# A change to a kernel

A Trainium2 kernel in Tile for eight cores. Each change is traced through the code before it is run; then its result is given, and at the end why.

## The inputs

From the reference program:

~~~python
D_MODEL = 1024
BATCH = 1
SEQ = 1024
DEPTH = 2
HEAD_DIM = 64
A_HEADS = 6
A_NOPE = 64
A_ROPE = 32
A_V = 64
Q_LORA = 768
KV_LORA = 256
ROPE_THETA = 10000.0
B_HEADS = 6
DILATED_PATTERNS = ((128, 1), (512, 4), (2048, 16))
C_HEADS = 4
IDX_HEADS = 8
IDX_DIM = 64
TOPK_MAX = 256
Q_BLOCK = 128
A_WIDTH = A_HEADS * A_V
B_WIDTH = B_HEADS * HEAD_DIM
C_WIDTH = C_HEADS * HEAD_DIM
MIX_WIDTH = A_WIDTH + B_WIDTH + C_WIDTH
N_ALIBI = B_HEADS + C_HEADS
SPLIT_SIZES = (Q_LORA, KV_LORA, A_ROPE,
               B_WIDTH, B_WIDTH, B_WIDTH,
               C_WIDTH, C_WIDTH, C_WIDTH,
               IDX_HEADS * IDX_DIM, IDX_DIM, IDX_HEADS,
               MIX_WIDTH)
IN_WIDTH = sum(SPLIT_SIZES)
SPLIT_POINTS = [int(v) for v in np.cumsum(SPLIT_SIZES)[:-1]]
ALPHA = (2 * DEPTH) ** 0.25
BETA = (8 * DEPTH) ** -0.25
kernel_name = "hybrid_mla_dilated_dsa_deepnorm"
F32 = jnp.float32
_drawn_inputs = setup_float32
def setup_float32(seed: int = 0) -> dict:
    key = jax.random.key(0)
    ks = jax.random.split(key, 14)
    nrm = jax.random.normal
    return {
        "x": nrm(ks[0], (BATCH, SEQ, D_MODEL), F32),
        "c": nrm(ks[1], (BATCH, D_MODEL), F32),
        "w_ada": nrm(ks[2], (DEPTH, D_MODEL, 3 * D_MODEL), F32) * (0.1 * D_MODEL ** -0.5),
        "b_ada": nrm(ks[3], (DEPTH, 3 * D_MODEL), F32) * 0.02,
        "w_in": nrm(ks[4], (DEPTH, D_MODEL, IN_WIDTH), F32) * D_MODEL ** -0.5,
        "q_norm_g": 1.0 + 0.02 * nrm(ks[5], (DEPTH, Q_LORA), F32),
        "kv_norm_g": 1.0 + 0.02 * nrm(ks[6], (DEPTH, KV_LORA), F32),
        "w_uq": nrm(ks[7], (DEPTH, Q_LORA, A_HEADS * (A_NOPE + A_ROPE)), F32) * Q_LORA ** -0.5,
        "w_uk": nrm(ks[8], (DEPTH, KV_LORA, A_HEADS * A_NOPE), F32) * KV_LORA ** -0.5,
        "w_uv": nrm(ks[9], (DEPTH, KV_LORA, A_HEADS * A_V), F32) * KV_LORA ** -0.5,
        "w_out": nrm(ks[10], (DEPTH, MIX_WIDTH, D_MODEL), F32) * (BETA * MIX_WIDTH ** -0.5),
        "ln_g": 1.0 + 0.02 * nrm(ks[11], (DEPTH, D_MODEL), F32),
        "ln_b": 0.02 * nrm(ks[12], (DEPTH, D_MODEL), F32),
    }
def setup_float32(seed=0):
    import zlib
    import numpy as np
    out = dict(_drawn_inputs(seed))
    spreads = {}
    factors = {'b_ada': 6.647, 'q_norm_g': 8.0, 'kv_norm_g': 8.0, 'w_uq': 2.985, 'w_uk': 3.328}
    for name, (base, spread) in spreads.items():
        noise = np.random.default_rng([zlib.crc32(name.encode()), seed]).standard_normal(out[name].shape)
        drawn = base * np.exp(spread * noise) if base else spread * noise
        out[name] = __import__('jax').numpy.asarray(drawn.astype(out[name].dtype))
    for name, factor in factors.items():
        out[name] = (out[name] * factor).astype(out[name].dtype)
    return out
def setup_inputs():
    return {k: jnp.asarray(v).astype(jnp.bfloat16) for k, v in setup_float32(0).items()}
~~~

## The kernel

This version passes the check below. Parts that the changes do not touch are left out, as marked.

~~~python
import math
from contextlib import ExitStack
from concourse.libnrt import PhysicalAddress, get_dma_mask_from_physical, logical_to_physical_core_id
import numpy as np
import ml_dtypes
import concourse.bass as bass
from concourse import mybir
F32 = mybir.dt.float32
F16 = mybir.dt.float16
BF16 = mybir.dt.bfloat16
OP = mybir.AluOpType
ACTF = mybir.ActivationFunctionType
AX = mybir.AxisListType
ALPHA = 4.0 ** 0.25
ASC = 96.0 ** -0.5
SLOPES = [2.0 ** (-8.0 * i / 10) for i in range(1, 11)]
GROUPS = [list(range(8))]
NBIS = 6
def input_shard_spec():
    r8 = ("core_a", "core_b", "hbm")
    return {
        "x": (None, r8, None),
        "w_ada": (None, None, r8),
        "b_ada": (None, r8),
    }
def _tables():
    S = 1024
# ... lines 28 to 33 left out
    cm = np.where(dist >= 0, 0.0, -1e30).astype(ml_dtypes.bfloat16).reshape(8, 128, S)
    def btab(d, slope, neg):
        mult = ((d >= 0) & (d <= 128)) * 1.0 + ((d >= 0) & (d <= 512) & (d % 4 == 0)) + ((d >= 0) & (d % 16 == 0))
        return np.where(mult > 0, np.log(np.maximum(mult, 1)) - slope * d, neg)
# ... lines 38 to 58 left out
def kernel(tc, ins, outs):
# ... lines 60 to 70 left out
    with ExitStack() as st:
        cpool = st.enter_context(tc.sbuf_pool(name="const", bufs=1))
# ... lines 73 to 75 left out
        ap1 = st.enter_context(tc.sbuf_pool(name="act1", bufs=1))
        ap2 = st.enter_context(tc.sbuf_pool(name="act2", bufs=2))
# ... lines 78 to 82 left out
        mm = nc.tensor.matmul
        def S_tile():
            return psS.tile([128, 1024], F32, name="S", tag="S")
        def v3(t):
            return t[:].rearrange("p (a b) -> p a b", b=128)
        def T_tile(dt=F16, w=1024):
            return psT.tile([128, w], dt, name="T", tag="T")
        def M_tile():
            return psM.tile([128, 512], F32, name="M", tag="M")
        pe_only = [None]
        def pe_manual(on, also=()):
            if on:
                pe_only[0] = tc.manual_schedule(engines={mybir.EngineType.PE, *also})
                pe_only[0].__enter__()
            else:
                pe_only[0].__exit__(None, None, None)
        wz = cpool.tile([128, 128], BF16, name="wz")
        nc.vector.memset(wz[:], 0.0)
        def warm(n):
            w = M_tile()
            for _ in range(n):
                mm(v3(w), wz[:], wz[:].unsqueeze(1).to_broadcast([128, 4, 128]), start=True, stop=True)
        def core_slice(t):
            return t[bass.ds(pid, 1), :, :].rearrange("o p n -> (o p) n")
        vecb = cpool.tile([48, 128], BF16, name="vecb")
        nc.vector.memset(vecb[:], 0.0)
        idf = cpool.tile([128, 128], F32, name="idf")
        wada = [w1.tile([128, 8, 384], BF16, name="wada0", tag="wo")]
# ... lines 111 to 119 left out
        xb = ap1.tile([128, 1024], BF16, name="xb", tag="th")
        nc.sync.dma_start(out=xb[:], in_=ins["x"][0, :, :])
        CH = {
# ... lines 123 to 126 left out
        ORDER = ["x1", "x0", "ckv", "cq0", "cq1", "kb", "vb", "qb", "kc", "vc", "qc", "g0", "g1", "g2"]
        def after(tile_, src):
            if src is None:
                nc.gpsimd.memset(tile_, 0.0)
            else:
                nc.scalar.copy(tile_, src)
        def load_w(l, d=None, names=ORDER, gates={}):
            d = {} if d is None else d
            for n in names:
                c0, n_ = CH[n]
                w = wpool.tile([128, 8, 384], BF16, name="wc", tag="wc")
# ... lines 138 to 141 left out
                if n == "x0" and l == 0:
                    cs_ = cpool.tile([128, 32], F32, name="cs")
                    nc.sync.dma_start(out=cs_[:], in_=core_slice(t_cs))
                    d["cs"] = cs_
                if n == "ckv":
                    up = d["up"] = w1.tile([128, 10, 576], BF16, name="wup", tag="wup")
# ... lines 148 to 152 left out
                if n == "cq1":
# ... lines 154 to 156 left out
                    nc.sync.dma_start(out=up[:, 0:6, :], in_=ins["w_uq"][l].rearrange("(k p) n -> p k n", p=128))
            return d
        def load_w_late(l, d, gate):
            wo = w1.tile([128, 8, 1024], BF16, name="wo", tag="wo")
            after(wo[0:1, 0, 0:1], gate)
            nc.sync.dma_start(out=wo[:], in_=ins["w_out"][l].rearrange("(k p) n -> p k n", p=128))
            lng = w1.tile([128, 1024], BF16, name="lng", tag="lng")
            lnb = w1.tile([128, 1024], BF16, name="lnb", tag="lnb")
            after(lnb[0:1, 0:1], None)
            nc.sync.dma_start(out=lng[:], in_=ins["ln_g"][l:l + 1, :].to_broadcast([128, 1024]))
            nc.sync.dma_start(out=lnb[:], in_=ins["ln_b"][l:l + 1, :].to_broadcast([128, 1024]))
            d.update(wo=wo, lng=lng, lnb=lnb)
        idb = cpool.tile([128, 128], BF16, name="idb")
        nc.vector.tensor_copy(idb[:], idf[:])
        idh = cpool.tile([128, 128], F16, name="idh")
        nc.vector.tensor_copy(idh[:], idf[:])
        ones = cpool.tile([128, 128], F32, name="ones")
        nc.vector.memset(ones[:], 1.0)
        mhalf = cpool.tile([128, 1], F32, name="mhalf")
        nc.vector.memset(mhalf[:], -0.5)
        dsl = cpool.tile([128, 4, 128], F16, name="dsl")
        for h in range(4):
            nc.gpsimd.tensor_scalar(dsl[:, h, :], idf[:], SLOPES[6 + h], 0.0, OP.mult, OP.add)
        iot = cpool.tile([128, 8], F32, name="iot")
        for j in range(8):
            nc.gpsimd.memset(iot[:, j:j + 1], float(j))
        pe_manual(True)
        warm(7)
        vt = psT.tile([128, 48], BF16, name="vt", tag="T")
        nc.tensor.transpose(vt[:], vecb[:], idb[0:48, 0:48])
        vec = cpool.tile([128, 48], F32, name="vec")
        nc.vector.tensor_copy(vec[:], vt[:])
        sc_t = cpool.tile([128, 8], F32, name="sc_t")
# ... lines 190 to 192 left out
        sc2 = cpool.tile([128, 8, 2], F16, name="sc2")
        nc.vector.tensor_copy(sc2[:, :, 0], sc_t[:])
        nc.vector.tensor_sub(sc2[:, :, 1], sc_t[:], sc2[:, :, 0])
        def open_exchange(l):
            gi, gcv, K1, Q1, KQ, V = [gp.tile(sh_, F16, name=n_, tag=n_) for n_, sh_ in (
                ("gi", [128, 8, 128]), ("gcv", [128, 8, 512]), ("K1", [128, 8, 2, 128]), ("Q1", [128, 8, 2, 128]), ("KQ", [64, 8, 2, 128]), ("V", [128, 8, 128]))]
            ma = cpool.tile([128, 8, 3], F32, name="mod_all%d" % l)
            cm = tc.collective(replica_groups=GROUPS, shared_outs=[gi[:], gcv[:], K1[:], Q1[:], KQ[:], V[:], ma[:]], sems=7)
            return cm, cm.__enter__(), ma, (gi, gcv, K1, Q1, KQ, V)
        def calc_mod(l, cc, ma):
            pm = psM.tile([128, 3, 2], F32, name="pm", tag="M")
            for j in range(3):
                for k in range(8):
                    mm(pm[:, j, :], wada[l][:, k, j * 128:(j + 1) * 128], sc2[:, k, :], start=(k == 0), stop=(k == 7))
            me = cpool.tile([128, 3], F32, name="mod_me%d" % l)
            mt = cpool.tile([128, 3], F32, name="mod_t%d" % l)
            nc.vector.tensor_add(mt[:], pm[:, :, 0], vec[:, 8 + 3 * l:11 + 3 * l])
            nc.vector.tensor_add(me[:], mt[:], pm[:, :, 1])
            cc.remote_dma_broadcast_einops(ma[:], me[:], remote_sem=cc.sems[6], repeat="R p f -> S p R f")
            cc.wait_inc(cc.sems[6], 16, acquire=[ma[:]])
            m = cpool.tile([128, 24], F32, name="modc%d" % l)
            nc.vector.tensor_copy(m[:], ma[:].rearrange("p r j -> p (r j)"))
            nc.vector.tensor_scalar(m[:, 8:24], m[:, 8:24], 1.0, None, OP.add)
            if l == 1:
                t = cpool.tile([128, 8], F32, name="lnmod")
                nc.vector.tensor_mul(t[:], vec[:, 38:46], m[:, 8:16])
                nc.vector.tensor_add(m[:, 0:8], m[:, 0:8], t[:])
                nc.vector.tensor_mul(m[:, 8:16], m[:, 8:16], vec[:, 30:38])
            return m, me
        exch = [open_exchange(0), None]
        mod0, me0 = calc_mod(0, exch[0][1], exch[0][2])
        modc = [mod0, None]
        ax = ap1.tile([128, 1024], F32, name="ax", tag="ax")
        nc.gpsimd.tensor_scalar(ax[:], xb[:], ALPHA, 0.0, OP.mult, OP.add)
        xsrc = xb
        W = load_w(0, None, ORDER[:4], {"x0": me0[0:1, 0:1], "up": me0[0:1, 1:2], "ckv": me0[0:1, 2:3], "cq0": me0[0:1, 1:2]})
        cmA = cpool.tile([128, 1024], BF16, name="cmA")
        def load_tables(gate):
            after(cmA[0:1, 0:1], gate)
            nc.sync.dma_start(out=cmA[:], in_=core_slice(t_cm))
            after(tb1[0:1, 0:1], gate)
            nc.sync.dma_start(out=tb1[:], in_=core_slice(t_t1))
            nc.sync.dma_start(out=tb2[:], in_=core_slice(t_t2))
            nc.sync.dma_start(out=nd[:], in_=core_slice(t_nd))
            nc.sync.dma_start(out=fl[:], in_=core_slice(t_fl))
        fl = cpool.tile([128, 17 + 6 * NBIS], F32, name="fl")
        tb1 = cpool.tile([128, 1024], F32, name="tb1")
        tb2 = cpool.tile([128, 2560], F16, name="tb2")
        nd = cpool.tile([128, 1024], F16, name="nd")
        def rstd_of(ss, n, eps, tag, eng=nc.vector):
            r = sm.tile([128, 1], F32, name="r" + tag, tag="r" + tag)
            eng.tensor_scalar(r[:], ss, 1.0 / n, eps, OP.mult, OP.add)
            r2 = sm.tile([128, 1], F32, name="q" + tag, tag="q" + tag)
            nc.gpsimd.tensor_tensor(r2[:], r[:], mhalf[:], OP.pow)
            return r2
        mK1 = gp.tile([128, 8, 2, 128], F16, name="mK1", tag="mK1")
        mQ1 = gp.tile([128, 8, 2, 128], F16, name="mQ1", tag="mQ1")
        krp = ap1.tile([128, 1, 96], F16, name="krp", tag="krp")
        qrp = ap1.tile([128, 6, 96], F16, name="qrp", tag="qrp")
        qiz = cpool.tile([128, 8, 128], F16, name="qiz")
        qcz = cpool.tile([128, 4, 128], F16, name="qcz")
# ... lines 254 to 260 left out
        for l in range(2):
            full_lo = l == 0
            mc = modc[l]
            hf = ap2.tile([128, 8, 128], F32, name="hf", tag="Sm")
            hh = ap1.tile([128, 8, 128], F16, name="hh", tag="hh")
            hl = ap1.tile([128, 8, 128], BF16, name="hl", tag="hl")
            xtb = [psT.tile([128, 4, 128], BF16 if l == 0 else F32, name="xt", tag="T") for _ in range(2)]
            for k in range(8):
                nc.tensor.transpose(xtb[k // 4][:, k % 4, :], xsrc[:, k * 128:(k + 1) * 128], idb[:] if l == 0 else idf[:])
            if l == 0:
                warm(8)
            def hmod(dst, k):
                if k < 4:
                    nc.vector.tensor_scalar(dst[:, k, :], xtb[k // 4][:, k % 4, :], mc[:, 8 + k:9 + k], mc[:, k:k + 1], OP.mult, OP.add)
                else:
                    nc.scalar.activation(dst[:, k, :], xtb[k // 4][:, k % 4, :], ACTF.Identity, scale=mc[:, 8 + k:9 + k], bias=mc[:, k:k + 1])
            for k in range(8):
                hmod(hh, k)
            def low_part():
                for k in range(8):
                    hmod(hf, k)
                for k in range(2):
                    ks = slice(k * 4, k * 4 + 4)
                    (nc.vector if k == 0 else nc.gpsimd).tensor_tensor(hl[:, ks, :], hf[:, ks, :], hh[:, ks, :], OP.subtract)
            if l == 0:
                low_part()
            def gt_(shape, name, dt=F16):
                return gp.tile(shape, dt, name=name, tag=name)
# ... lines 289 to 291 left out
            mV = gt_([128, 8, 128], "mV")
            cc_cm, cc, _, (gi, gcv, K1, Q1, KQ, V) = exch[l]
            def row_proj(o, w, c0, n, lo=False):
                steps = [(hh, k) for k in range(8)] + ([(hl, k) for k in range(8)] if lo else [])
                for i, (h, k) in enumerate(steps):
                    mm(o, h[:, k, :], w[:, k, c0:c0 + n], start=(i == 0), stop=(i == len(steps) - 1))
            def col_proj(o, wf, lo=False, gap=0):
                steps = [(hh, k) for k in range(8)] + ([(hl, k) for k in range(8)] if lo else [])
                for i, (h, k) in enumerate(steps):
                    if i == 8 and gap:
                        warm(gap)
                    mm(o, wf(k), h[:, k, :], start=(i == 0), stop=(i == len(steps) - 1))
            def rope(dst, src, nh, eng=nc.vector):
                t1 = ap1.tile([128, 6, 32], F32, name="rp1", tag="rp1")
                t2 = ap1.tile([128, 6, 32], F32, name="rp2", tag="rp2")
                cs = cst
                cb = cs[:, 0:16].unsqueeze(1).to_broadcast([128, nh, 16])
                sb = cs[:, 16:32].unsqueeze(1).to_broadcast([128, nh, 16])
                eng.tensor_tensor(t1[:, 0:nh, 0:16], src[:, :, 0:16], cb, OP.mult)
                eng.tensor_tensor(t1[:, 0:nh, 16:32], src[:, :, 0:16], sb, OP.mult)
                eng.tensor_tensor(t2[:, 0:nh, 0:16], src[:, :, 16:32], sb, OP.mult)
                eng.tensor_tensor(t2[:, 0:nh, 16:32], src[:, :, 16:32], cb, OP.mult)
                eng.tensor_tensor(dst[:, 0:nh, 64:80], t1[:, 0:nh, 0:16], t2[:, 0:nh, 0:16], OP.subtract)
                eng.tensor_tensor(dst[:, 0:nh, 80:96], t1[:, 0:nh, 16:32], t2[:, 0:nh, 16:32], OP.add)
            up = W["up"]
            sh = ap1.tile([128, 3, 128], F16, name="sh", tag="sh")
            sl = ap1.tile([128, 3, 128], F16, name="sl", tag="sl")
            def stg(ps_, scale, eng=nc.vector):
                nc.scalar.mul(sh[:], ps_[:, 0:3, :], scale)
                if eng is nc.gpsimd:
                    sf = ap1.tile([128, 3, 128], F32, name="sf", tag="th")
                    nc.scalar.mul(sf[:], ps_[:, 0:3, :], scale)
                    nc.gpsimd.tensor_tensor(sl[:], sf[:], sh[:], OP.subtract)
                    return
                nc.vector.scalar_tensor_tensor(sl[:], ps_[:, 0:3, :], scale, sh[:], OP.mult, OP.subtract)
            cst = cst if l else W["cs"]
            pe_manual(False)
            ms = tc.manual_schedule(engines={mybir.EngineType.Pool, mybir.EngineType.PE, mybir.EngineType.DVE})
            ms.__enter__()
            def send_all(i, g, m):
                cc.remote_dma_broadcast_einops(g[:], m[:], remote_sem=cc.sems[i], repeat="R p f -> S p R f")
                cc.wait_inc(cc.sems[i], 16, acquire=[g[:]])
            def send_a2a(i, g, m):
                if len(g.shape) == 4:
                    ga, ma = g[:].rearrange("p r a b -> p r (a b)"), m[:].rearrange("p r a b -> p r (a b)")
                else:
                    ga, ma = g[:], m[:]
                cc.remote_dma_broadcast_einops(ga, ma, remote_sem=cc.sems[i], rearrange="R p S f -> S p R f")
                cc.wait_inc(cc.sems[i], 16, acquire=[g[:]])
            w = W["x1"]
            pk = M_tile()
            col_proj(pk[0:64, 0:128], lambda k: w[:, k, 256:320], lo=full_lo, gap=6)
            nc.scalar.copy(mi[0:64, :], pk[0:64, 0:128])
            nc.vector.tensor_copy(mi[64:128, :], pk[0:64, 0:128])
            send_all(0, gi, mi)
            if l == 0:
                load_w(0, W, ORDER[4:7], {"cq1": None, "kb": None, "vb": None})
                load_tables(None)
                load_w(0, W, ORDER[7:12])
            pw = M_tile()
            row_proj(pw[:, 0:8], w, 320, 8, lo=full_lo)
            wi = sm.tile([128, 8], F32, name="wi", tag="wi")
            nc.vector.tensor_copy(wi[:], pw[:, 0:8])
            if l == 1:
                low_part()
            pk = M_tile()
            for t in range(4):
                ww = W["x0"] if t < 2 else W["x1"]
                col_proj(v3(pk)[:, t, :], lambda k: ww[:, k, (t % 2) * 128:(t % 2) * 128 + 128], lo=full_lo)
            nc.scalar.copy(qiz[0:64, 0:8:2, :], v3(pk)[0:64, :, :])
            nc.scalar.copy(qiz[64:128, 1:8:2, :], v3(pk)[64:128, :, :])
            dg = ap1.tile([128, 8, 128], F16, name="dg", tag="yT")
            for h in range(8):
                nc.gpsimd.tensor_scalar(dg[:, h, :], idh[:], wi[:, h:h + 1], 1.0, OP.mult, OP.mult)
            w = W["ckv"]
            pc = M_tile()
            row_proj(pc[:, 0:288], w, 0, 288, lo=True)
            rope(krp, pc[:, 256:288].unsqueeze(1), 1)
            junk = ap2.tile([128, 1024], F16, name="junk", tag="Pt")
            ss = sm.tile([128, 1], F32, name="ss", tag="ss")
            nc.scalar.activation(junk[:, 0:256], pc[:, 0:256], ACTF.Square, accum_out=ss[:])
            rk = rstd_of(ss[:], 256, 1e-6, "k")
            ckn = ap2.tile([128, 768], F32, name="ckn", tag="Sm")
            nc.vector.tensor_scalar(ckn[:, 0:256], pc[:, 0:256], rk[:], None, OP.mult)
            score = ap1.tile([128, 1024], F32, name="score", tag="score")
            mx2 = sm.tile([128, 2], F32, name="mx2", tag="mx2")
            mn2 = sm.tile([128, 2], F32, name="mn2", tag="mn2")
            rls, pss = {}, {}
            def sc_l(n):
                half, pr = n // 4, n % 4
                L = S_tile()
                for j in range(2):
                    mm(v3(L)[:, j * 4:(j + 1) * 4, :], qiz[:, pr * 2 + j, :], gi[:, half * 4:half * 4 + 4, :], start=True, stop=True)
                rl = rls[n] = ap2.tile([128, 1024], F16, name="rl", tag="P")
                if n % 3 == 2:
                    nc.vector.tensor_scalar(rl[:], L[:], 0.0, None, OP.max)
                else:
                    nc.scalar.activation(rl[:], L[:], ACTF.Relu)
            def sc_acc(n):
                half, pr = n // 4, n % 4
                if pr == 0:
                    pss[half] = psT.tile([128, 512], F32, name="ps", tag="T")
                ps = pss[half]
                for j in range(2):
                    mm(ps[:], dg[:, pr * 2 + j, :], rls[n][:, j * 512:(j + 1) * 512], start=(pr == 0 and j == 0), stop=(pr == 3 and j == 1))
                if pr == 3:
                    hs = slice(half * 512, half * 512 + 512)
                    nc.vector.tensor_reduce(mn2[:, half:half + 1], ps[:], AX.X, OP.min)
                    nc.vector.tensor_tensor_reduce(score[:, hs], ps[:], cmA[:, hs], 1.0, -1e30, OP.add, OP.max, mx2[:, half:half + 1])
            dgf = ap2.tile([128, 8, 128], F32, name="dgf", tag="Sm")
            for t in range(8):
                nc.gpsimd.tensor_scalar(dgf[:, t, :], idf[:], mc[:, 16 + t:17 + t], 1.0, OP.mult, OP.mult)
            sc_l(0)
            sc_l(1)
            pt = T_tile()
            nc.tensor.transpose(pt[0:96, 0:128], krp[:, 0, :], idh[:])
            nc.scalar.copy(mK1[64:96, 0:6, 1, :], pt[64:96, 0:128].unsqueeze(1).to_broadcast([32, 6, 128]))
            ptf = psT.tile([128, 2, 128], F32, name="ptf", tag="T")
            for k in range(2):
                nc.tensor.transpose(ptf[:, k, :], ckn[:, k * 128:(k + 1) * 128], idf[:])
            ck_f = ap1.tile([128, 2, 128], F32, name="ck_f", tag="th")
            ck_h = ap1.tile([128, 2, 128], F16, name="ck_h", tag="ckh")
            ck_l = ap1.tile([128, 2, 128], BF16, name="ck_l", tag="ckl")
            for k in range(2):
# ... lines 416 to 421 left out
            pkn = psS.tile([128, 8, 128], F32, name="pkn", tag="S")
            for t in range(3):
                i = 0
                for c_ in (ck_h, ck_l):
                    for k in range(2):
                        mm(pkn[:, t, :], up[:, 6 + k, t * 128:(t + 1) * 128], c_[:, k, :], start=(i == 0), stop=(i == 3))
                        i += 1
            stg(pkn, 1.0)
# ... lines 430 to 434 left out
            nc.gpsimd.tensor_copy(mK1[64:128, 1:6:2, 0, :], sl[64:128, :, :])
            pv = M_tile()
            i = 0
            for c_ in (ck_h, ck_l):
                for k in range(2):
                    mm(pv[:, 0:384], c_[:, k, :], up[:, 8 + k, 0:384], start=(i == 0), stop=(i == 3))
                    i += 1
            nc.scalar.copy(mV[:, 0:6, 0:64], pv[:, 0:384].rearrange("p (a b) -> p a b", b=64))
# ... lines 443 to 446 left out
            if l == 1:
                ax = ap1.tile([128, 1024], F32, name="ax", tag="ax")
                nc.gpsimd.tensor_tensor(ax[:], xsrc[:], ln0[0][:], OP.mult)
                nc.gpsimd.tensor_tensor(ax[:], ax[:], ln0[1][:], OP.add)
                nc.gpsimd.tensor_scalar(ax[:], ax[:], ALPHA, 0.0, OP.mult, OP.add)
            upn = w1.tile([128, 6, 384], BF16, name="upn", tag="upn")
            nc.gpsimd.tensor_copy(upn[:].rearrange("p k (h b) -> p k h b", b=64), up[:, 0:6, :].rearrange("p k (h b) -> p k h b", b=96)[:, :, :, 0:64])
            gb = ap1.tile([128, 1024], F32, name="gb", tag="gb")
            def gate_row(q):
                pg = M_tile()
                for t in range(4):
                    mm(pg[:, t * 128:(t + 1) * 128], ones[:], dgf[:, q * 4 + t, :], start=True, stop=True)
                nc.scalar.mul(gb[:, q * 512:(q + 1) * 512], pg[:], 0.5)
            mx = sm.tile([128, 1], F32, name="mx", tag="mx")
            mn = sm.tile([128, 1], F32, name="mn", tag="mn")
            rng = sm.tile([128, 1], F32, name="rng", tag="rng")
            thr = sm.tile([128, 1], F32, name="thr", tag="thr")
            nc.vector.tensor_max(mx[:], mx2[:, 0:1], mx2[:, 1:2])
            nc.vector.tensor_tensor(mn[:], mn2[:, 0:1], mn2[:, 1:2], OP.min)
# ... lines 466 to 470 left out
            inv = sm.tile([128, 1], F32, name="inv", tag="inv")
            nc.vector.reciprocal(inv[:], rng[:])
            nbi = sm.tile([128, 1], F32, name="nbi", tag="nbi")
            nc.vector.scalar_tensor_tensor(nbi[:], mn[:], -1.0, inv[:], OP.mult, OP.mult)
            s16 = ap1.tile([128, 1024], F16, name="s16", tag="yT")
            nc.scalar.activation(s16[:], score[:], ACTF.Relu, scale=inv[:], bias=nbi[:])
            kK = fl[:, 11 + nq:14 + nq]
            lv = sm.tile([128, 2, 3], F32, name="lv", tag="lv")
            nc.vector.tensor_copy(lv[:, 0, :], q3[:, nq - 3:nq])
            cnt = sm.tile([128, NBIS, 3], F32, name="cnt", tag="cnt")
            tb = sm.tile([128, 3], F32, name="tb", tag="tb")
            ind = sm.tile([128, 3], F32, name="ind", tag="ind")
            nab = sm.tile([128, 1], F32, name="nab", tag="nab")
            junk8 = ap1.tile([128, 1024], BF16, name="junk8", tag="junk8")
            junk9 = ap1.tile([128, 1024], BF16, name="junk9", tag="y")
            dd = sm.tile([128, 1], F32, name="dd", tag="dd")
            def search_round(k):
                t, t_ = lv[:, k % 2, :], lv[:, (k + 1) % 2, :]
                nc.scalar.activation(junk9[:], s16[:], ACTF.Sign, bias=t[:, 0:1], accum_out=cnt[:, k, 0:1])
                for j in (1, 2):
                    nc.vector.tensor_scalar(junk8[:], s16[:], t[:, j:j + 1], None, OP.is_ge, OP.add, accum_out=cnt[:, k, j:j + 1])
                nc.vector.tensor_add(tb[:], t, q3[:, 3 * (NBIS + k):3 * (NBIS + k) + 3])
                nc.vector.scalar_tensor_tensor(ind[:], cnt[:, k, :], 1.0, kK, OP.mult, OP.is_ge, accum_out=nab[:])
                nc.vector.scalar_tensor_tensor(t_, q3[:, 3 * k:3 * k + 3], nab[:], tb[:], OP.mult, OP.add)
            def finish_search():
                wl = q3[:, 3 * NBIS - 2:3 * NBIS - 1]
                nc.vector.scalar_tensor_tensor(thr[:], wl, -0.5, lv[:, NBIS % 2, 1:2], OP.mult, OP.add)
                hi = sm.tile([128, 1], F32, name="hi", tag="hi")
# ... lines 499 to 501 left out
                cl = sm.tile([128, NBIS, 3], F32, name="cl", tag="cl")
                chi = sm.tile([128, 1], F32, name="chi", tag="chi")
# ... lines 504 to 507 left out
                sw = ap2.tile([128, 1024], F32, name="sw", tag="Sm")
# ... lines 509 to 511 left out
                m8 = sm.tile([128, 8], F32, name="m8", tag="m8")
# ... lines 513 to 515 left out
                oh = sm.tile([128, 8], F32, name="oh", tag="oh")
# ... lines 517 to 520 left out
                dl = sm.tile([128, 1], F32, name="dl", tag="dl")
                nc.vector.scalar_tensor_tensor(dl[:], dd[:], 1.0 - 2.0 ** -20, thr[:], OP.mult, OP.add)
                selm = ap1.tile([128, 1024], F16, name="selm", tag="junk8")
                nc.vector.tensor_scalar(selm[:], score[:], dl[:], 30000.0, OP.is_lt, OP.mult)
                yield selm
            cqs = ap2.tile([128, 768], F32, name="cqs", tag="Sm")
            gq = w1.tile([128, 768], BF16, name="gq", tag="lng")
            after(gq[0:1, 0:1], None)
            nc.sync.dma_start(out=gq[:], in_=ins["q_norm_g"][l:l + 1, :].to_broadcast([128, 768]))
            ss2 = sm.tile([128, 2], F32, name="ss2", tag="ss2")
            junk = ap2.tile([128, 1024], F16, name="junk", tag="Pt")
            search_round(0)
            for i in range(2):
                p_ = M_tile()
                row_proj(p_[:, 0:384], W["cq%d" % i], 0, 384, lo=True)
                nc.scalar.activation(junk[:, 0:384], p_[:, 0:384], ACTF.Square, accum_out=ss2[:, i:i + 1])
                nc.scalar.copy(cqs[:, i * 384:(i + 1) * 384], p_[:, 0:384])
# ... lines 538 to 540 left out
            ssq = sm.tile([128, 1], F32, name="ssq", tag="ssq")
# ... lines 542 to 544 left out
            def put_b(name, m1, j, scale):
                pk = M_tile()
                for t in range(3):
                    col_proj(v3(pk)[:, t, :], lambda k: W[name][:, k, t * 128:(t + 1) * 128])
                sb_ = ap2.tile([128, 3, 128], F16, name="sb_", tag="sb_")
                nc.scalar.mul(sb_[:], v3(pk)[:, 0:3, :], scale)
                nc.gpsimd.tensor_copy(m1[0:64, 6, 0, :], sb_[0:64, 0, :])
                nc.gpsimd.tensor_copy(m1[0:64, 7, 0, :], sb_[64:128, 0, :])
                mq = mKQ[:, :, j, :].rearrange("p (a b) f -> p a b f", b=2)
                for t in range(2):
                    nc.gpsimd.tensor_copy(mq[:, 2 * t, :, :], sb_[0:64, 1 + t, :].unsqueeze(1).to_broadcast([64, 2, 128]))
                    nc.gpsimd.tensor_copy(mq[:, 2 * t + 1, :, :], sb_[64:128, 1 + t, :].unsqueeze(1).to_broadcast([64, 2, 128]))
            search_round(3)
            put_b("kb", mK1, 0, 1.0)
            search_round(4)
            pv = M_tile()
            row_proj(pv[:, 0:384], W["vb"], 0, 384)
            pvv = pv[:, 0:384].rearrange("p (a b) -> p a b", b=64)
            nc.scalar.copy(mV[:, 6:8, 0:64], pvv[:, 0:2, :])
            nc.scalar.copy(mV[:].rearrange("p (a b) f -> p a b f", b=2)[:, :, :, 64:128], pvv[:, 2:6, :].unsqueeze(2).to_broadcast([128, 4, 2, 64]))
            send_a2a(1, K1, mK1)
            send_a2a(2, V, mV)
            if l == 0:
                load_w(0, W, ORDER[12:], {"g1": None})
            else:
                load_w_late(l, W, None)
            cq_h = ap1.tile([128, 6, 128], F16, name="cq_h", tag="cth")
            cq_l = ap1.tile([128, 6, 128], BF16, name="cq_l", tag="ctl")
            ptf = psS.tile([128, 8, 128], F32, name="ptq", tag="S")
            gate_row(0)
            gate_row(1)
            for k in range(6):
                nc.tensor.transpose(ptf[:, k, :], cqs[:, k * 128:(k + 1) * 128], idf[:])
            nc.scalar.copy(cq_h[:], ptf[:, 0:6, :])
            nc.vector.tensor_sub(cq_l[:], ptf[:, 0:6, :], cq_h[:])
            search_round(5)
            put_b("qb", mQ1, 1, -0.125)
            fin = finish_search()
            next(fin)
            next(fin)
            pr_ = M_tile()
            for k in range(6):
                mm(pr_[:, 0:192].rearrange("p (h b) -> p h b", b=32), cq_h[:, k, :], up[:, k, :].rearrange("p (h b) -> p h b", b=96)[:, :, 64:96], start=(k == 0), stop=(k == 5))
            prs = ap1.tile([128, 6, 32], F32, name="prs", tag="th")
            nc.scalar.mul(prs[:], pr_[:, 0:192].rearrange("p (h b) -> p h b", b=32), -ASC)
            rope(qrp, prs, 6, nc.gpsimd)
            pqn = psS.tile([128, 8, 128], F32, name="pqn", tag="S")
            for t in range(3):
                i = 0
                for c_ in (cq_h, cq_l):
                    for k in range(6):
                        mm(pqn[:, t, :], upn[:, k, t * 128:(t + 1) * 128], c_[:, k, :], start=(i == 0), stop=(i == 11))
                        i += 1
            pk = M_tile()
            for t in range(2):
                col_proj(v3(pk)[:, t, :], lambda k: W["kc"][:, k, t * 128:(t + 1) * 128])
            nc.scalar.copy(mcv[:, 0:256], pk[:, 0:256])
            pv = M_tile()
            row_proj(pv[:, 0:256], W["vc"], 0, 256)
            nc.scalar.copy(mcv[:, 256:512], pv[:, 0:256])
# ... lines 605 to 616 left out
            selm = next(fin)
            send_a2a(3, Q1, mQ1)
            send_a2a(4, KQ, mKQ)
            send_all(5, gcv, mcv)
            cc_cm.__exit__(None, None, None)
            if l == 0:
                load_w_late(l, W, None)
                wada1 = wpool.tile([128, 8, 384], BF16, name="wada1", tag="wc")
                after(wada1[0:1, 0, 0:1], None)
                wada.append(wada1)
            pk = M_tile()
            for t in range(2):
                col_proj(v3(pk)[:, t, :], lambda k: W["qc"][:, k, t * 128:(t + 1) * 128])
            for j in range(2):
                js = slice(64 * j, 64 * j + 64)
                nc.scalar.mul(qcz[js, j:4:2, :], v3(pk)[js, 0:2, :], -0.125)
            gt = ap1.tile([128, 1024], F32, name="gt", tag="gt")
            g_ps = {}
            def gate(i, part=0, parts=1):
                g0, gn = [(0, 384), (384, 384), (768, 256)][i]
                if part == 0:
                    g_ps[i] = M_tile()
                p_ = g_ps[i]
                steps = [(hh, k) for k in range(8)]
                n = len(steps) // parts
                for j in range(part * n, part * n + n):
                    h, k = steps[j]
                    mm(p_[:, 0:gn], h[:, k, :], W["g%d" % i][:, k, 0:gn], start=(j == 0), stop=(j == len(steps) - 1))
                if part < parts - 1:
                    return
                th = ap1.tile([128, 384], F32, name="th", tag="th")
                hs = slice(g0, g0 + gn)
                nc.scalar.activation(th[:, 0:gn], p_[:, 0:gn], ACTF.Tanh, scale=0.5)
                nc.vector.scalar_tensor_tensor(gt[:, hs], th[:, 0:gn], 1.0, p_[:, 0:gn], OP.add, OP.mult)
            gate(0)
            gate(1)
# ... lines 653 to 658 left out
            os1, or1, os2, or2 = [gp.tile([128, 8, 64], F32, name=n, tag=n) for n in ("os1", "or1", "os2", "or2")]
            qsel = ap1.tile([64, 4, 128], F16, name="qsel", tag="qsel")
            qa = ap1.tile([64, 4, 128], F16, name="qa", tag="qa")
            y = ap1.tile([128, 1024], F16, name="y", tag="y")
            gv = gt[:].rearrange("p (a b) -> p a b", b=64)
            yv = y[:].rearrange("p (a b) -> p a b", b=64)
            o2 = ap1.tile([128, 4, 64], F32, name="o2", tag="o2")
            yT = ap1.tile([128, 8, 128], F16, name="yT", tag="yT")
            so = [None]
            wo16 = W["wo"][:].bitcast(F16)
            def mk1(b):
                def scores(o, r0, r1):
                    mm(o, Q1[:, b, 0, :], K1[:, r0:r1, 0, :], start=True, stop=False)
                    mm(o, Q1[0:96, b, 1, :], K1[0:96, r0:r1, 1, :], start=False, stop=True)
                def store(o, ri):
                    nc.vector.tensor_scalar(os1[:, b, :], o, ri, None, OP.mult)
                return b + 1, scores, lambda: tb1[:, (7 - b) * 128:1024], lambda r: V[:, r, 0:64], store
            def mk2(u):
                nb = 2 * u + 2
                off = sum((2 * v + 2) * 128 for v in range(u))
                def scores(o, r0, r1):
                    mm(o, qsel[:, u, :], KQ[:, r0:r1, 0, :], start=True, stop=True)
                def store(o, ri):
                    nc.vector.scalar_tensor_tensor(os2[:, 2 * u:2 * u + 2, :], o.unsqueeze(1).to_broadcast([128, 2, 64]), ri, fl[:, 2 * u:2 * u + 2].unsqueeze(2).to_broadcast([128, 2, 64]), OP.mult, OP.mult)
                return nb, scores, lambda: tb2[:, off:off + nb * 128], lambda r: V[:, r, 64:128], store
            def mk3(h):
                def scores(o, r0, r1):
                    mm(o, qcz[:, h, :], gcv[:, r0:r1, (h // 2) * 128:(h // 2) * 128 + 128], start=True, stop=False)
                    mm(o, dsl[:, h, :], nd[:, r0 * 128:r1 * 128].rearrange("p (a b) -> p a b", b=128), start=False, stop=True)
                def store(o, ri):
                    hs = slice(768 + h * 64, 832 + h * 64)
                    nc.vector.scalar_tensor_tensor(y[:, hs], o, ri, gt[:, hs], OP.mult, OP.mult)
                return 8, scores, lambda: selm[:], lambda r: gcv[:, r, 256 + h * 64:320 + h * 64], store
            units = [mk1(b) for b in range(8)] + [mk2(u) for u in range(4)] + [mk3(h) for h in range(4)]
            N = len(units)
            ctx = [{} for _ in range(N)]
            def st_s(i):
                nb, scores, mask, vfn, store = units[i]
                S = ctx[i]["S"] = S_tile()
                for r0 in range(0, nb, 4):
                    r1 = min(nb, r0 + 4)
                    scores(v3(S)[:, r0:r1, :], r0, r1)
            def st_max(i):
                nb, scores, mask, vfn, store = units[i]
                wd = nb * 128
                Sm = ctx[i]["Sm"] = ap2.tile([128, 1024], F32, name="Sm", tag="Sm")
                mx_ = ctx[i]["mx"] = sm.tile([128, 1], F32, name="mxh", tag="mxh")
                nc.vector.tensor_tensor_reduce(Sm[:, 0:wd], ctx[i]["S"][:, 0:wd], mask(), 1.0, 3e38, OP.add, OP.min, mx_[:])
            def st_exp(i):
                wd = units[i][0] * 128
                P = ctx[i]["P"] = ap2.tile([128, 1024], F16, name="P", tag="P")
                rs = ctx[i]["rs"] = s4.tile([128, 1], F32, name="rs", tag="rs")
                nc.scalar.activation(P[:, 0:wd], ctx[i]["Sm"][:, 0:wd], ACTF.Exp, bias=ctx[i]["mx"][:], scale=-1.0, accum_out=rs[:])
            def st_t(i):
                pt = ctx[i]["pt"] = T_tile()
                for r in range(units[i][0]):
                    nc.tensor.transpose(pt[:, r * 128:(r + 1) * 128], ctx[i]["P"][:, r * 128:(r + 1) * 128], idh[:])
            def st_rec(i):
                ri = ctx[i]["ri"] = s4.tile([128, 1], F32, name="ri", tag="ri")
                nc.vector.reciprocal(ri[:], ctx[i]["rs"][:])
            def st_ev(i, eng):
                wd = units[i][0] * 128
                PT = ctx[i]["PT"] = ap2.tile([128, 1024], F16, name="PT", tag="Pt")
                if eng is nc.scalar:
                    nc.scalar.copy(PT[:, 0:wd], ctx[i]["pt"][:, 0:wd])
                else:
                    nc.vector.tensor_copy(PT[:, 0:wd], ctx[i]["pt"][:, 0:wd])
            def st_o(i):
                nb, scores, mask, vfn, store = units[i]
                o = ctx[i]["o"] = M_tile()
                for r in range(nb):
                    mm(o[:, 0:64], ctx[i]["PT"][:, r * 128:(r + 1) * 128], vfn(r), start=(r == 0), stop=(r == nb - 1))
            def st_out(i):
                units[i][4](ctx[i]["o"][:, 0:64], ctx[i]["ri"][:])
            def y_tr(k0, k1):
                pt = psS.tile([128, 1024], F16, name="yt", tag="S") if k0 == 0 else T_tile()
                for k in range(k0, k1):
                    nc.tensor.transpose(pt[:, k * 128:(k + 1) * 128], y[:, k * 128:(k + 1) * 128], idh[:])
                nc.scalar.copy(yT[:, k0:k1, :], v3(pt)[:, k0:k1, :])
            def y_mm(half, k0, k1):
                if so[0] is None:
                    so[0] = S_tile()
                hs = slice(half * 512, half * 512 + 512)
                for k in range(k0, k1):
                    mm(so[0][:, hs], yT[:, k, :], wo16[:, k, hs], start=(k == 0), stop=(k == 7))
            ET = mybir.EngineType
            WSC = {9: (0,), 10: (1,), 11: (2,), 12: (3,), 13: (4,), 14: (5,), 15: (6,)} if l == 0 else {c_ + 2: (c_,) for c_ in range(8)}
            ms = tc.manual_schedule(engines={ET.Pool, ET.PE, ET.DVE, ET.Activation})
            ms.__enter__()
            cco_cm = tc.collective(replica_groups=GROUPS, shared_outs=[or1[:], or2[:]], sems=2)
            cc = cco_cm.__enter__()
            kqv = KQ[:].rearrange("p (u b) a f -> p u b a f", b=2)
            for u in range(4):
                nc.gpsimd.tensor_scalar(qsel[:, u, :], kqv[:, u, 0, 1, :], fl[0:64, 2 * u:2 * u + 1], 1.0, OP.mult, OP.mult)
                nc.gpsimd.tensor_scalar(qa[:, u, :], kqv[:, u, 1, 1, :], fl[0:64, 2 * u + 1:2 * u + 2], 1.0, OP.mult, OP.mult)
            nc.gpsimd.tensor_tensor(qsel[:], qsel[:], qa[:], OP.add)
            st_s(0)
            for i in range(N + 3):
# ... lines 757 to 760 left out
                if 0 <= i - 3 < N:
                    if i - 3 == N - 1:
                        orv = or2[:].rearrange("p (a b) f -> p a b f", b=2)
                        nc.vector.tensor_tensor(o2[:], orv[:, :, 0, :], orv[:, :, 1, :], OP.add)
                        nc.vector.tensor_tensor(yv[:, 8:12, :], o2[:], gv[:, 8:12, :], OP.mult)
# ... lines 766 to 772 left out
                if 0 <= i - 2 < N:
                    st_rec(i - 2)
                    st_ev(i - 2, nc.vector if i % 2 else nc.scalar)
                if i < N:
                    st_exp(i)
                if i == 14:
                    nc.vector.tensor_tensor(yv[:, 0:8, :], or1[:], gv[:, 0:8, :], OP.mult)
                if i == 16:
                    y_tr(0, 4)
                if i == 17:
                    y_mm(0, 0, 4)
                if 0 <= i - 3 < N:
                    st_out(i - 3)
                if l == 0 and 3 <= i < 5:
                    gate(2, i - 3, 2)
                for c_ in WSC.get(i, ()):
                    nc.gpsimd.tensor_tensor(wo16[:, c_, :], W["wo"][:, c_, :], gb[:], OP.mult)
                if i - 3 == 7:
                    send_a2a(0, or1, os1)
                    if l == 0:
                        load_w(1, Wn, ORDER[2:3], {"ckv": None, "up": None})
                if i - 3 == 11:
                    send_a2a(1, or2, os2)
                    if l == 0:
                        load_w(1, Wn, ORDER[3:], {"cq0": None, "cq1": None})
                if i == 17:
                    cco_cm.__exit__(None, None, None)
            if l == 0:
                nc.vector.tensor_tensor(wo16[:, 7, :], W["wo"][:, 7, :], gb[:], OP.mult)
            y_mm(1, 0, 4)
            y_tr(6, 8)
            y_mm(0, 4, 6)
            y_mm(1, 4, 6)
            y_mm(0, 6, 8)
            y_mm(1, 6, 8)
            ms.__exit__(None, None, None)
            pe_manual(True, (ET.DVE,) if l == 1 else ())
            if l == 0:
                exch[1] = open_exchange(1)
                modc[1] = calc_mod(1, exch[1][1], exch[1][2])[0]
                warm(15)
            z = ap2.tile([128, 1024], F32, name="z", tag="Sm")
            zj = ap2.tile([128, 1024], F16, name="zj", tag="P")
            sz = sm.tile([128, 4], F32, name="sz", tag="sz")
            for half in range(2):
                hs = slice(half * 512, half * 512 + 512)
                nc.vector.scalar_tensor_tensor(z[:, hs], so[0][:, hs], 1.0, ax[:, hs], OP.mult, OP.add, accum_out=sz[:, half:half + 1])
                nc.scalar.activation(zj[:, hs], z[:, hs], ACTF.Square, accum_out=sz[:, 2 + half:3 + half])
            mean = sm.tile([128, 1], F32, name="mean", tag="mean")
            var = sm.tile([128, 1], F32, name="var", tag="var")
            nc.vector.tensor_scalar(mean[:], sz[:, 0:1], sz[:, 1:2], 1.0 / 1024, OP.add, OP.mult)
            m2 = sm.tile([128, 1], F32, name="m2", tag="m2")
            nc.vector.tensor_mul(m2[:], mean[:], mean[:])
            def centre(half):
                hs = slice(half * 512, half * 512 + 512)
                nc.vector.scalar_tensor_tensor(z[:, hs], z[:, hs], mean[:], W["lng"][:, hs], OP.subtract, OP.mult)
# ... lines 829 to 833 left out
            if l == 0:
# ... lines 835 to 839 left out
                W = Wn
            else:
                xo = ap1.tile([128, 1024], BF16, name="xo", tag="junk8")
# ... lines 843 to 846 left out
                ev = w1.tile([128, 8, 1024], BF16, name="ev", tag="wo")
                with tc.collective(replica_groups=GROUPS, shared_outs=[ev[:]], sems=2) as cc:
                    for arm in tc.SwitchCoreId([mybir.EngineType.Pool]):
                        rank = arm.logical % 8
# ... lines 851 to 853 left out
                        for half in range(2):
                            hs = slice(half * 512, half * 512 + 512)
                            cc.remote_dma(ev[:, rank, hs], xo[:, hs], remote_sem=cc.sems[half], pid=pa.pnc, routing_id=pa.rid, dma_engine_mask=mask)
                        if rank == 0:
                            total = sum(bin(get_dma_mask_from_physical(logical_to_physical_core_id(arm.logical + r, arm.node_id_4), dst)).count("1") for r in range(8))
                            for half in range(2):
                                cc.wait_inc(cc.sems[half], total, acquire=[ev[:, :, half * 512:half * 512 + 512]])
                pe_manual(False)
                with tc.If(pid == 0):
# ... lines 863 to 866 left out
~~~

## The check

Each version is built for the chip and then run in the instruction-level simulator with its race detector on. The run must end, and the outputs must be finite and agree with the reference within bounds. A version can fail by a data race, a semaphore race, a deadlock, NaN or inf, wrong values, a read of memory that it has not written, or a refusal by the build. The simulator fills memory that was never written with NaN and refuses most reads of bytes that still belong to an earlier tile. Tile gives a tile its slot at its first write; tiles of one tag take their slots in the order in which the code first writes them, while other ready work may be reordered; a deadlock over slots is found when the kernel is built.

## Change 1, to the kernel above

~~~diff
--- before.py
+++ after.py
@@ -196,10 +196,10 @@
         def open_exchange(l):
             gi, gcv, K1, Q1, KQ, V = [gp.tile(sh_, F16, name=n_, tag=n_) for n_, sh_ in (
                 ("gi", [128, 8, 128]), ("gcv", [128, 8, 512]), ("K1", [128, 8, 2, 128]), ("Q1", [128, 8, 2, 128]), ("KQ", [64, 8, 2, 128]), ("V", [128, 8, 128]))]
-            ma = cpool.tile([128, 8, 3], F32, name="mod_all%d" % l)
-            cm = tc.collective(replica_groups=GROUPS, shared_outs=[gi[:], gcv[:], K1[:], Q1[:], KQ[:], V[:], ma[:]], sems=7)
+            ma = cpool.tile([128, 8, 3], F32, name="mod_all%d" % l) if l == 0 else None
+            cm = tc.collective(replica_groups=GROUPS, shared_outs=[gi[:], gcv[:], K1[:], Q1[:], KQ[:], V[:]] + ([ma[:]] if l == 0 else []), sems=7 if l == 0 else 6)
             return cm, cm.__enter__(), ma, (gi, gcv, K1, Q1, KQ, V)
-        def calc_mod(l, cc, ma):
+        def calc_mod(l, cc, ma, sem):
             pm = psM.tile([128, 3, 2], F32, name="pm", tag="M")
             for j in range(3):
                 for k in range(8):
@@ -208,8 +208,10 @@
             mt = cpool.tile([128, 3], F32, name="mod_t%d" % l)
             nc.vector.tensor_add(mt[:], pm[:, :, 0], vec[:, 8 + 3 * l:11 + 3 * l])
             nc.vector.tensor_add(me[:], mt[:], pm[:, :, 1])
-            cc.remote_dma_broadcast_einops(ma[:], me[:], remote_sem=cc.sems[6], repeat="R p f -> S p R f")
-            cc.wait_inc(cc.sems[6], 16, acquire=[ma[:]])
+            cc.remote_dma_broadcast_einops(ma[:], me[:], remote_sem=sem, repeat="R p f -> S p R f")
+            cc.wait_inc(sem, 16, acquire=[ma[:]])
+            return me
+        def spread_mod(l, ma):
             m = cpool.tile([128, 24], F32, name="modc%d" % l)
             nc.vector.tensor_copy(m[:], ma[:].rearrange("p r j -> p (r j)"))
             nc.vector.tensor_scalar(m[:, 8:24], m[:, 8:24], 1.0, None, OP.add)
@@ -218,9 +220,10 @@
                 nc.vector.tensor_mul(t[:], vec[:, 38:46], m[:, 8:16])
                 nc.vector.tensor_add(m[:, 0:8], m[:, 0:8], t[:])
                 nc.vector.tensor_mul(m[:, 8:16], m[:, 8:16], vec[:, 30:38])
-            return m, me
+            return m
         exch = [open_exchange(0), None]
-        mod0, me0 = calc_mod(0, exch[0][1], exch[0][2])
+        me0 = calc_mod(0, exch[0][1], exch[0][2], exch[0][1].sems[6])
+        mod0 = spread_mod(0, exch[0][2])
         modc = [mod0, None]
         ax = ap1.tile([128, 1024], F32, name="ax", tag="ax")
         nc.gpsimd.tensor_scalar(ax[:], xb[:], ALPHA, 0.0, OP.mult, OP.add)
@@ -398,7 +401,7 @@
                     hs = slice(half * 512, half * 512 + 512)
                     nc.vector.tensor_reduce(mn2[:, half:half + 1], ps[:], AX.X, OP.min)
                     nc.vector.tensor_tensor_reduce(score[:, hs], ps[:], cmA[:, hs], 1.0, -1e30, OP.add, OP.max, mx2[:, half:half + 1])
-            dgf = ap2.tile([128, 8, 128], F32, name="dgf", tag="Sm")
+            dgf = ap1.tile([128, 8, 128], F32, name="dgf", tag="gt")
             for t in range(8):
                 nc.gpsimd.tensor_scalar(dgf[:, t, :], idf[:], mc[:, 16 + t:17 + t], 1.0, OP.mult, OP.mult)
             sc_l(0)
@@ -406,6 +409,14 @@
             pt = T_tile()
             nc.tensor.transpose(pt[0:96, 0:128], krp[:, 0, :], idh[:])
             nc.scalar.copy(mK1[64:96, 0:6, 1, :], pt[64:96, 0:128].unsqueeze(1).to_broadcast([32, 6, 128]))
+            gb = ap1.tile([128, 1024], F32, name="gb", tag="gb")
+            def gate_row(q):
+                pg = M_tile()
+                for t in range(4):
+                    mm(pg[:, t * 128:(t + 1) * 128], ones[:], dgf[:, q * 4 + t, :], start=True, stop=True)
+                nc.scalar.mul(gb[:, q * 512:(q + 1) * 512], pg[:], 0.5)
+            gate_row(0)
+            gate_row(1)
             ptf = psT.tile([128, 2, 128], F32, name="ptf", tag="T")
             for k in range(2):
                 nc.tensor.transpose(ptf[:, k, :], ckn[:, k * 128:(k + 1) * 128], idf[:])
@@ -451,12 +462,6 @@
                 nc.gpsimd.tensor_scalar(ax[:], ax[:], ALPHA, 0.0, OP.mult, OP.add)
             upn = w1.tile([128, 6, 384], BF16, name="upn", tag="upn")
             nc.gpsimd.tensor_copy(upn[:].rearrange("p k (h b) -> p k h b", b=64), up[:, 0:6, :].rearrange("p k (h b) -> p k h b", b=96)[:, :, :, 0:64])
-            gb = ap1.tile([128, 1024], F32, name="gb", tag="gb")
-            def gate_row(q):
-                pg = M_tile()
-                for t in range(4):
-                    mm(pg[:, t * 128:(t + 1) * 128], ones[:], dgf[:, q * 4 + t, :], start=True, stop=True)
-                nc.scalar.mul(gb[:, q * 512:(q + 1) * 512], pg[:], 0.5)
             mx = sm.tile([128, 1], F32, name="mx", tag="mx")
             mn = sm.tile([128, 1], F32, name="mn", tag="mn")
             rng = sm.tile([128, 1], F32, name="rng", tag="rng")
@@ -571,8 +576,6 @@
             cq_h = ap1.tile([128, 6, 128], F16, name="cq_h", tag="cth")
             cq_l = ap1.tile([128, 6, 128], BF16, name="cq_l", tag="ctl")
             ptf = psS.tile([128, 8, 128], F32, name="ptq", tag="S")
-            gate_row(0)
-            gate_row(1)
             for k in range(6):
                 nc.tensor.transpose(ptf[:, k, :], cqs[:, k * 128:(k + 1) * 128], idf[:])
             nc.scalar.copy(cq_h[:], ptf[:, 0:6, :])
@@ -745,7 +748,8 @@
             WSC = {9: (0,), 10: (1,), 11: (2,), 12: (3,), 13: (4,), 14: (5,), 15: (6,)} if l == 0 else {c_ + 2: (c_,) for c_ in range(8)}
             ms = tc.manual_schedule(engines={ET.Pool, ET.PE, ET.DVE, ET.Activation})
             ms.__enter__()
-            cco_cm = tc.collective(replica_groups=GROUPS, shared_outs=[or1[:], or2[:]], sems=2)
+            ma1 = cpool.tile([128, 8, 3], F32, name="mod_all1") if l == 0 else None
+            cco_cm = tc.collective(replica_groups=GROUPS, shared_outs=[or1[:], or2[:]] + ([ma1[:]] if l == 0 else []), sems=3 if l == 0 else 2)
             cc = cco_cm.__enter__()
             kqv = KQ[:].rearrange("p (u b) a f -> p u b a f", b=2)
             for u in range(4):
@@ -787,6 +791,8 @@
                     gate(2, i - 3, 2)
                 for c_ in WSC.get(i, ()):
                     nc.gpsimd.tensor_tensor(wo16[:, c_, :], W["wo"][:, c_, :], gb[:], OP.mult)
+                if l == 0 and i == 12:
+                    calc_mod(1, cc, ma1, cc.sems[2])
                 if i - 3 == 7:
                     send_a2a(0, or1, os1)
                     if l == 0:
@@ -809,7 +815,7 @@
             pe_manual(True, (ET.DVE,) if l == 1 else ())
             if l == 0:
                 exch[1] = open_exchange(1)
-                modc[1] = calc_mod(1, exch[1][1], exch[1][2])[0]
+                modc[1] = spread_mod(1, ma1)
                 warm(15)
             z = ap2.tile([128, 1024], F32, name="z", tag="Sm")
             zj = ap2.tile([128, 1024], F16, name="zj", tag="P")
~~~

### Trace

1. Hunks in order.
 - `open_exchange`: `ma` and the seventh semaphore exist only for layer 0; layer 1 has six shared outputs and `sems=6`.
 - `calc_mod` takes `sem` and returns `me`; a new `spread_mod(l, ma)` builds `modc`.
 - Layer 0's call is split in two.
 - `dgf` moves from pool act2 tag "Sm" (two slots) to act1 tag "gt" (one slot).
 - `gb`, `gate_row` and both calls move up, to just before `ptf`; two "M" PSUM tiles come earlier.
 - The old definition and the old calls go.
 - `ma1` is a third shared output of the output collective in layer 0, `sems=3`.
 - `calc_mod(1, cc, ma1, cc.sems[2])` is added at i == 12.
 - After the loop only `spread_mod(1, ma1)` stays.

2. Semaphore indices. In exchange 0, `send_all(0..)`, `send_a2a(1,2,3,4)` and `send_all(5)` use 0 to 5, and modulation uses 6, so seven suffice. In exchange 1 the same sends use 0 to 5 and nothing reads `sems[6]`, so six suffice. In the output collective, `send_a2a(0, or1, os1)` and `send_a2a(1, or2, os2)` use 0 and 1, and modulation uses 2. Each is raised by one transfer and waited for once. The count of 16 belongs to the same broadcast call with the same `me` [128,3] and eight cores as before. No wait can be met by a different transfer's increments.

3. Names. `exch[l]` is unpacked as `cc_cm, cc, _, (...)`; the third field is None in layer 1 and discarded. With `ma` None, `ma[:]` is guarded by `l == 0`. `me0` now comes from `return me` and still feeds the gates of `load_w(0, ...)`. `ma1` is assigned in layer 0 before use and is read only under `if l == 0`. `cc` at i == 12 is the output collective's, since `cc = cco_cm.__enter__()` precedes the loop and it is left only at i == 17.

4. `dgf` under tag "gt". Both tiles are 1024 fp32 per partition, 4096 bytes, so the slot does not grow. Layer 0 first writes: `dgf` by Pool, then `gt` by DVE in `gate(0)`. The last reads of `dgf` are the matmuls of `gate_row(1)`, now far ahead of `gate(0)` on PE. Layer 1: `dgf` waits for layer 0's `gt`, whose last readers are the `mk3` stores and the `yv` products, all DVE work finished in layer 0's loop and needing nothing of layer 1. Would leaving `gate_row` at its old place have mattered? It was moved too, and even there it preceded `gate(0)`.

5. Tag "Sm" without `dgf`. The order is now hf, ckn, cqs, sw, the sixteen Sm tiles, z. With two slots, `cqs` needs an hf or ckn slot: hf is consumed by `low_part`, ckn by the two `ptf` transposes, both earlier on their queues. If layer 1's `xsrc` is the old z (the assignment is in left-out lines), one slot may be held until `ax`; ckn's slot is still free for cqs, and `ax`, on Pool, is traced before `sw`. There is one claimant fewer than before, so no new wait appears.

6. Does `gate_row` on PE now wait for a Pool instruction that waits for PE? The Pool order is: gate memsets, eight `dg` operations, the `pow` for `rk`, eight `dgf` operations. `dgf` needs `idf`, `mc` and the "gt" slot. The `pow` sits in front of it, and `ckn` already needed that `pow` before the `ptf` transposes. So everything Pool must do before `dgf`, the memsets on "wc" included, was already needed by PE at this spot. The eight `dgf` operations add no PE dependency. No cycle forms; PE only stalls longer.

7. PSUM for the moved rows. The "M" sequence becomes the indexer pk, pc, pg, pg, pv. The pool's depth is in left-out lines; suppose two. The first pg takes pk's place after the `qiz` copies; the second takes pc's after `rope`, the Square activation and `ckn`. Those run on DVE and ACT with inputs already issued. `pv` then waits for the first `nc.scalar.mul` into `gb`, which needs only pg. Each pg is four groups in 128-column quarters of one 2 KiB bank, each a single start-and-stop matmul. The Trainium skill's PSUM page says `first_mm` clears bits, not data, so finished quarters survive.

8. `gb` written earlier. Layer 1's `gb` reuses the slot of layer 0's. Layer 0's readers are the `WSC` products (channels 0 to 6 at i = 9 to 15) and `wo16[:, 7, :]` on DVE after the loop; all lie in layer 0. Layer 1's first reader is i = 2. `ones` is set up before the layer loop.

9. `pm` inside the loop. At i = 12, `st_out(9)` has been traced, then `WSC` channel 3, then `pm`. With two "M" buffers, o(8) was released by `st_out(8)` at i = 11, so `pm` can take that slot while o(9) drains. DVE reads `pm` in `mt` and `me` at this point of its queue, then goes on to i = 13. PE writes o(10) at i = 13 after `pm`. PE, DVE, Pool and ACT all follow this one program order, so no inversion exists. If `gate(2)` holds a tile, it does so from i = 3 to 4 only.
 `pm` has six columns: groups j = 0, 1, 2 each run k = 0 to 7 to the end before the next starts, so no open group loses its bits. Each VectorE add reads one PSUM tensor, within that engine's limit.

10. Operands at i = 12. `sc2` and `vec` are constants written before the layers; `vec[:, 11:14]` is in range of 48. `wada[1]` exists by append before the loop, where its first element is zeroed. Is its DMA issued by then? That line is not printed; it lies in the omitted lines before or inside the loop, which leaves a residual uncertainty. The old reader came after the loop, and no omitted range lies between the loop's end and that reader. Reading earlier can only release its "wc" slot sooner, for the loads traced at i = 14.

11. Pool waits across cores. Pool's sequence is the or1 send and wait at i = 10, the modulation send and wait at i = 12, the or2 send and wait at i = 14. Every core runs the same order. `me` at i = 12 needs PE and DVE work through iteration 12, which rests on `qsel` built before the loop and on exchange data already received; `os2` units 10 and 11 come later. Nothing before `me` on PE or DVE needs Pool work behind this wait: `or1` is read at i = 14, and `wo16` rows by `y_mm` at i = 17 or later. Every core therefore reaches its send.

12. Lifetime of `ma1`. It is a constant-pool tile of 96 bytes, in place of the same tile created in `open_exchange`. It is listed in `shared_outs`, so peers write only inside that collective. `wait_inc(sem, 16, acquire=[ma[:]])` is issued before the exit at i = 17. `spread_mod` reads it on DVE after that acquire, with no later writer. The values equal the old ones: same weights, bias rows and `lnmod` arithmetic.

13. The removed modulation round in exchange 1. Did it hold back later sends? The first remote write there is now `gi`, which is itself a shared output of that collective, as are K1, Q1, KQ, V and gcv. Protection of the peers' buffers comes from the collective's own list, not from `ma`.

14. Weighing. No certain fault was found. The riskiest new access is the read of `pm` and `wada[1]` inside the four-engine manual order at i = 12. It is closed by the place after `st_out` and by the slot freed at i = 11, with the unprinted DMA of `wada1` as the remaining doubt. The forecast is a pass.

Verdict before the run: it passes the check (chance of passing: 85 in 100).

### Result

The version passed the check.

## Why change 1 passed

A near version deadlocked:

~~~text
concourse.bass_interp.DeadlockException: Deadlock detected!
Tile dgf_1828 (needed by I-1829, InstTensorScalarPtr from kernel.py::406) is waiting for a slot of tag 'Sm' of pool 'act2' (bufs=2); all of that tag's slots are held by ckn_1823, z_1663.
Tile wc_1497 (needed by I-1498, InstDMACopy from kernel.py::140) is waiting for a slot of tag 'wc' (without tag= or offset=, a tile's tag is its name) of pool 'w' (bufs=7); all of that tag's slots are held by wc_1479, wc_1482, wc_1487, wc_1489, wc_1491, wc_1493, wc_1495.
If the tiles on a line above must be live at the same time, raise bufs= for their tag or give some of them another tag.
[cut]
~~~

From that version to this one:

~~~diff
--- before.py
+++ after.py
@@ -402,5 +402,5 @@
                     nc.vector.tensor_reduce(mn2[:, half:half + 1], ps[:], AX.X, OP.min)
                     nc.vector.tensor_tensor_reduce(score[:, hs], ps[:], cmA[:, hs], 1.0, -1e30, OP.add, OP.max, mx2[:, half:half + 1])
-            dgf = ap2.tile([128, 8, 128], F32, name="dgf", tag="Sm")
+            dgf = ap1.tile([128, 8, 128], F32, name="dgf", tag="gt")
             for t in range(8):
                 nc.gpsimd.tensor_scalar(dgf[:, t, :], idf[:], mc[:, 16 + t:17 + t], 1.0, OP.mult, OP.mult)
~~~

The easiest place to break is `dgf`, now read on PE before the `ptf` transposes. In layer 1 the two "Sm" slots can be held by `z` from layer 0 and by `ckn`; layer 1's `hf` is already consumed. The near version left `dgf` in "Sm", and its message says `dgf_1828` waits because all slots are held by `ckn_1823` and `z_1663`.

`ckn` is released only by `nc.tensor.transpose(ptf[:, k, :], ckn...)`, which in the manual PE order stands behind `gate_row(0)` and `gate_row(1)`; both read `dgf`. `z` is released, likely, by the Pool line `nc.gpsimd.tensor_tensor(ax[:], xsrc[:], ...)`, which stands behind the `dgf` writes in the manual Pool order (the assignment of `xsrc` is left out). Each holder waits for the tile that wants its slot. The "wc" line is likely a consequence.

The line that prevents this is `dgf = ap1.tile(..., tag="gt")`. That slot's earlier tenant, layer 0's `gt`, has its printed readers in layer 0's loop. In the starting kernel `dgf` also used "Sm", but `gate_row` came after `ptf`, so `ckn` was freed first.

Deciding rule, from the message and the code: a tile's first write waits for a slot, and in a manual order no instruction behind that write, or behind a reader waiting for it, can run to free the slot.

On a chip. No chip run of this version is shown, and a pass in the simulator leaves that open.

The trace in hindsight. Steps 4 and 6 decided it: `dgf` needs only the "gt" slot, and Pool work ahead of it was already needed by PE at that spot. Step 5 noted that `z` may hold an "Sm" slot; the message confirms that it did, but the trace did not spell out the cycle the tag change avoids.

One step is false. Step 11, "Pool's sequence is the or1 send and wait": `cc.wait_inc` by default executes nothing and holds no engine; later accesses of the `acquire` buffers wait. Its conclusion stands. Step 6's list of Pool work is incomplete: in layer 1 `low_part` puts its `nc.gpsimd` subtract into `hl` on that queue before the `dg` operations; PE already needed it for `pc`, so that conclusion stands too.

Step 7 supposed two "M" buffers, step 9 relied on the place of `st_o`, whose calls are in left-out lines, step 10 left the DMA of `wada1` open, and step 13 relied on the collective's own protection. The pass shows only that none of these made a fault in the simulator; it does not show the depth of the "M" pool.

To carry over. When a reader is moved earlier in a manual engine order, list the holders of its tile's slots and check that at least one of them is released without an instruction now behind that reader or behind the tile's own write.
